# A change to a kernel

A Trainium2 kernel in Tile. Each change is traced through the code before it is run; then its result is given, and at the end why.

## The inputs

From the reference program:

~~~python
D_MODEL = 1024
BATCH = 1
SEQ = 1024
DEPTH = 1
CHUNK = 64
N_META = 16
D_MIX = D_MODEL
D_LRU = D_MIX // 2
D_ATT = D_MIX - D_LRU
N_ATT_HEADS = 4
ATT_VDIM = D_ATT // N_ATT_HEADS
ATT_QKDIM = ATT_VDIM // 2
D_QK = N_ATT_HEADS * 2 * ATT_QKDIM
ROT_DIM = ATT_QKDIM // 4
ROPE_THETA = 500000.0
N_LRU_BLOCKS = 8
LRU_BLOCK = D_LRU // N_LRU_BLOCKS
CONV_W = 4
LRU_C = 8.0
Q_BLOCK = 128
EPS = 1e-6
SUBLN_EPS = 1e-5
D_IN = 2 * D_QK + D_ATT + D_ATT + D_LRU + D_LRU
kernel_name = "hybrid_diffattn_rglru_meta_chunk_causal"
_first_inputs = setup_inputs
_narrow_inputs = setup_inputs
~~~

The reference program's inputs, by name, type and shape:

~~~text
x: float32 [1, 1024, 1024]
meta_tokens: float32 [16, 1024]
norm_w: float32 [1, 1024]
w_in: float32 [1, 1024, 3072]
conv_w: float32 [1, 4, 512]
conv_b: float32 [1, 512]
w_rgate: float32 [1, 8, 64, 64]
b_rgate: float32 [1, 512]
w_igate: float32 [1, 8, 64, 64]
b_igate: float32 [1, 512]
lru_L: float32 [1, 512]
lambda_q1: float32 [1, 64]
lambda_k1: float32 [1, 64]
lambda_q2: float32 [1, 64]
lambda_k2: float32 [1, 64]
subln_w: float32 [1, 128]
w_out: float32 [1, 1024, 1024]
final_norm_w: float32 [1024]
~~~

## The kernel

This version passes the check below.

~~~python
from contextlib import ExitStack
import numpy as np
import concourse.bass as bass
import concourse.tile as tile
from concourse import mybir
from concourse._compat import with_exitstack
F32 = mybir.dt.float32
F32R = mybir.dt.float32r
F16 = mybir.dt.float16
BF16 = mybir.dt.bfloat16
AF = mybir.ActivationFunctionType
OP = mybir.AluOpType
AX = mybir.AxisListType
P = 128
NM = 16
S = 1024
T = NM + S
D = 1024
KC = D // P
NT = S // P
NH = 4
NMAP = 8
NB = 4
LAM_INIT = 0.2
EPS = 1e-6
SUBLN_EPS = 1e-5
LOG2E = 1.4426950408889634
NEG = -3.0e38
G_XL, G_GL, G_Q, G_K, G_GA, G_V = range(6)
@with_exitstack
def hybrid_layer_kernel(ctx: ExitStack, tc: tile.TileContext, xT, x, metaT, meta, w6, nwT,
                        par, wg, lamv, subw, w_out, fnw, cosT, sinT, ident, sel, bmask, out):
    nc = tc.nc
    V, A, G, PE = nc.vector, nc.scalar, nc.gpsimd, nc.tensor
    dma = nc.sync.dma_start
    const = ctx.enter_context(tc.tile_pool(name="const", bufs=1))
    big = ctx.enter_context(tc.tile_pool(name="big", bufs=1))
    dram = ctx.enter_context(tc.tile_pool(name="dram", bufs=1, space=bass.MemoryType.DRAM))
    psS = ctx.enter_context(tc.tile_pool(name="psS", bufs=2, space=bass.MemoryType.PSUM))
    psM = ctx.enter_context(tc.tile_pool(name="psM", bufs=3, space=bass.MemoryType.PSUM))
    psO = ctx.enter_context(tc.tile_pool(name="psO", bufs=1, space=bass.MemoryType.PSUM))
    ctx.enter_context(tc.manual_schedule())
    BUFS = {"X": 16, "W": 10, "raw": 5, "work": 12, "K": 4, "V": 4}
    def slot(tag, shape, dt=F32, name=None):
        return big.tile(shape, dt, tag=tag, bufs=BUFS[tag], name=name or tag)
    def cst(shape, dt=F32, name=None):
        return const.tile(shape, dt, name=name)
    def bank(shape, dt=F32, name="psm"):
        return psM.tile(shape, dt, tag="M", name=name)
    def two_banks():
        return psS.tile([P, S], F32, tag="S", name="pss")
    bg = []
    credit = [0.0]
    def tick(us):
        credit[0] = min(credit[0] + us, 4.0)
        while bg and bg[0][0] <= credit[0]:
            c, f = bg.pop(0)
            credit[0] -= c
            if f is None:
                break
            f()
    def later(*items):
        bg.extend(items)
    def soon(*items):
        bg[0:0] = items
    CH = 1.3
    nw = cst([P, KC], name="nw")
    dma(nw, nwT)
    xs, wt = {}, {}
    f2 = {g: cst([P, KC], name=f"f2_{g}") for g in (G_Q, G_K, G_V)}
    ss = cst([P, NT + 1], name="ss")
    V.memset(ss, 1.0)
    def xk(hl, h, k):
        return xs[hl, h, k // 2][:, k % 2, :]
    def load_x(k, h):
        c = slice(h * 512, (h + 1) * 512)
        if k % 2 == 0:
            for hl in range(2):
                xs[hl, h, k // 2] = slot("X", [P, 2, 512], F32R, name="xs")
        r = slot("work", [P, 512], name="xraw")
        dma(r, xT[k * P:(k + 1) * P, c])
        hi, lo = xk(0, h, k), xk(1, h, k)
        A.activation(hi, r, AF.Copy, scale=nw[:, k:k + 1])
        V.scalar_tensor_tensor(lo, r, nw[:, k:k + 1], hi.bitcast(F32), op0=OP.mult, op1=OP.subtract)
    raws = {}
    def fetch_w(g, k):
        r = raws[g, k] = slot("raw", [P, 512], name="wraw")
        dma(r, w6[g, k * P:(k + 1) * P, :])
    def split_w(g, k):
        r = raws.pop((g, k))
        w = slot("W", [P, 2, 512], F32R, name="w")
        A.activation(w[:, 0, :], r, AF.Copy)
        if g in f2:
            A.activation(w[:, 1, :], r, AF.Square, scale=nw[:, k:k + 1], accum_out=f2[g][:, k:k + 1])
        V.tensor_tensor(w[:, 1, :], r, w[:, 0, :].bitcast(F32), op=OP.subtract)
        wt[g, k] = w
    def load_xt(t):
        n = P if t < NT else NM
        r = slot("work", [n, D], name="xt")
        dma(r, x[t * P:(t + 1) * P, :] if t < NT else meta)
        A.activation(r, r, AF.Square, accum_out=ss[:n, t:t + 1])
    def fm_step(ps, g, b, k, h):
        w = wt[g, k]
        c = slice(b * P, (b + 1) * P)
        PE.matmul(ps, w[:, 0, c], xk(0, h, k), start=(k == 0), stop=False)
        PE.matmul(ps, w[:, 0, c], xk(1, h, k), start=False, stop=False)
        PE.matmul(ps, w[:, 1, c], xk(0, h, k), start=False, stop=(k == KC - 1))
    def fm_block(g, b):
        ps = two_banks()
        for k in range(KC):
            for h in range(2):
                fm_step(ps[:, h * 512:(h + 1) * 512], g, b, k, h)
            yield ps
    def tm_step(ps, g, t, k):
        h, c = t // 4, slice(t % 4 * P, (t % 4 + 1) * P)
        w = wt[g, k]
        PE.matmul(ps, xk(0, h, k)[:, c], w[:, 0, :], start=(k == 0), stop=False)
        PE.matmul(ps, xk(1, h, k)[:, c], w[:, 0, :], start=False, stop=False)
        PE.matmul(ps, xk(0, h, k)[:, c], w[:, 1, :], start=False, stop=(k == KC - 1))
    def meta_mm(ps, g, k):
        PE.matmul(ps, xm[:, k, :], wt[g, k][:, 0, :], start=(k == 0), stop=False)
        PE.matmul(ps, xm[:, k, :], wt[g, k][:, 1, :], start=False, stop=(k == KC - 1))
    def meta_rows(ps):
        m = slot("raw", [2 * NM, 512], name="mrows")
        A.copy(m, ps)
        return m
    def meta_cols(m):
        ps = bank([P, 4, NM], name="psmc")
        for b in range(4):
            PE.matmul(ps[:, b, :], m[:, b * P:(b + 1) * P], sl[:, 0:NM], start=True, stop=True)
        mc = cst([P, 4, NM], name="mcol")
        V.tensor_copy(mc, ps)
        return mc
    def head_start(k):
        fetch_w(G_XL, k)
        split_w(G_XL, k)
        load_x(k, 0)
        load_x(k, 1)
    pxa, pxb = two_banks(), two_banks()
    px6, px7, px8 = (bank([P, 512], name="psx") for _ in range(3))
    px9 = psO.tile([P, 512], F32, tag="O", name="psx4")
    halves = [(pxa[:, 0:512], pxa[:, 512:]), (pxb[:, 0:512], pxb[:, 512:]), (px6, px7), (px8, px9)]
    for k in range(KC - 2):
        head_start(k)
        for h in range(2):
            for b in range(NB):
                fm_step(halves[b][h], G_XL, b, k, h)
        if k == 1:
            xm_raw = slot("raw", [P, KC, NM], name="xm_raw")
            dma(xm_raw, metaT)
            pr = cst([P, NB, 8], name="pr")
            dma(pr, par)
            lm = slot("raw", [P, 4, 64], name="lm")
            dma(lm, bass.AP(tensor=lamv.tensor, offset=lamv.offset, ap=[[0, P], [64, 4], [1, 64]]))
            sl = cst([32, P], name="sl")
            dma(sl, sel)
            sw8 = cst([P, 1], name="sw8")
            dma(sw8, subw)
        if k >= 2:
            load_xt(2 * k - 4)
            load_xt(2 * k - 3)
        if k == 3:
            xm = cst([P, KC, 2 * NM], F32R, name="xm")
            xmf = slot("raw", [P, KC, NM], name="xmf")
            V.tensor_tensor(xmf, xm_raw, nw.unsqueeze(2).to_broadcast([P, KC, NM]), op=OP.mult)
            V.tensor_copy(xm[:, :, 0:NM], xmf)
            V.tensor_tensor(xm[:, :, NM:], xmf, xm[:, :, 0:NM].bitcast(F32), op=OP.subtract)
            pw = cst([P, 16], name="pw")
            V.memset(pw, -0.5)
            two = cst([P, 16], name="two")
            V.memset(two, 2.0)
            e16 = cst([P, 1], name="e16")
            V.memset(e16, 2.0 ** -116)
            mone = cst([P, 1], name="mone")
            V.memset(mone, -1.0)
            V.tensor_scalar(sw8, sw8, 1.0 - LAM_INIT, None, op0=OP.mult)
            lp = slot("raw", [P, 2, 64], name="lp")
            V.tensor_tensor(lp, lm[:, 0:2, :], lm[:, 2:4, :], op=OP.mult)
            ld = cst([P, 2], name="ld")
            V.tensor_reduce(ld, lp, axis=AX.X, op=OP.add)
            V.tensor_scalar(ld, ld, LOG2E, None, op0=OP.mult)
            G.tensor_tensor(ld, two[:, 0:2], ld, op=OP.pow)
            nL = cst([P, NB], name="nL")
            V.tensor_scalar(nL, pr[:, :, 7], -1.0, None, op0=OP.mult)
            e = cst([P, NB], name="spe")
            V.tensor_tensor(e, nL, pr[:, :, 7], op=OP.min)
            V.tensor_scalar(e, e, LOG2E, None, op0=OP.mult)
            G.tensor_tensor(e, two[:, 0:NB], e, op=OP.pow)
    load_xt(NT)
    head_start(KC - 2)
    head_start(KC - 1)
    fetch_w(G_K, 0)
    fetch_w(G_K, 1)
    split_w(G_K, 0)
    fetch_w(G_K, 2)
    split_w(G_K, 1)
    fetch_w(G_K, 3)
    rstd = cst([P, NT + 1], name="rstd")
    V.tensor_scalar(ss, ss, 1.0 / D, EPS, op0=OP.mult, op1=OP.add)
    G.tensor_tensor(rstd, ss, pw[:, :NT + 1], op=OP.pow)
    r_d = dram.tile([1, T], F32, name="r_d")
    rt = r_d.tensor
    dma(bass.AP(tensor=rt, offset=r_d.offset, ap=[[1, NM], [1, 1]]), rstd[:NM, NT:NT + 1])
    dma(bass.AP(tensor=rt, offset=r_d.offset + NM, ap=[[1, P], [P, NT]]), rstd[:, 0:NT])
    Rb = slot("V", [P, T], name="Rb")
    dma(Rb, bass.AP(tensor=rt, offset=r_d.offset, ap=[[0, P], [1, T]]))
    def last_two(b):
        for k in (KC - 2, KC - 1):
            for h in range(2):
                fm_step(halves[b][h], G_XL, b, k, h)
    XL = [slot("work", [P, T], name="XL") for _ in range(NB)]
    def xl_evac(b):
        if b < 2:
            V.tensor_tensor(XL[b][:, NM:], (pxa, pxb)[b], Rb[:, NM:], op=OP.mult)
        else:
            for h in range(2):
                s = slice(NM + h * 512, NM + (h + 1) * 512)
                V.tensor_tensor(XL[b][:, s], halves[b][h], Rb[:, s], op=OP.mult)
    last_two(2)
    xl_evac(2)
    last_two(0)
    xl_evac(0)
    last_two(1)
    psmx = bank([2 * NM, 512], name="psmr")
    for k in range(6):
        meta_mm(psmx, G_XL, k)
    xl_evac(1)
    for k in range(2, 6):
        split_w(G_K, k)
        if k < 4:
            fetch_w(G_K, k + 2)
    last_two(3)
    for k in (6, 7):
        meta_mm(psmx, G_XL, k)
    mrx = meta_rows(psmx)
    xl_evac(3)
    for k in (6, 7):
        fetch_w(G_K, k)
        split_w(G_K, k)
    nlam = cst([P, 1], name="nlam")
    V.tensor_tensor(nlam, ld[:, 1:2], ld[:, 0:1], op=OP.subtract)
    V.tensor_scalar(nlam, nlam, -LAM_INIT, None, op0=OP.add)
    lnsw = cst([P, 1], name="lnsw")
    V.tensor_scalar(lnsw, nlam, -1.0, None, op0=OP.mult)
    V.tensor_tensor(lnsw, lnsw, nlam, op=OP.max)
    V.tensor_scalar(lnsw, lnsw, float(T), 1.0, op0=OP.mult, op1=OP.add)
    A.activation(lnsw, lnsw, AF.Ln)
    V.tensor_scalar(lnsw, lnsw, -1.0, 14.0 / LOG2E, op0=OP.mult, op1=OP.add)
    z = cst([P, NB], name="spz")
    V.tensor_scalar(z, e, 2.0, None, op0=OP.add)
    V.reciprocal(z, z)
    V.tensor_tensor(z, z, e, op=OP.mult)
    z2 = cst([P, NB], name="spz2")
    V.tensor_tensor(z2, z, z, op=OP.mult)
    sp4 = cst([P, NB], name="sp4")
    V.tensor_scalar(sp4, z2, 1.0 / 17, 1.0 / 15, op0=OP.mult, op1=OP.add)
    for c in (13, 11, 9, 7, 5, 3, 1):
        V.tensor_tensor(sp4, sp4, z2, op=OP.mult)
        V.tensor_scalar(sp4, sp4, 1.0 / c, None, op0=OP.add)
    V.scalar_tensor_tensor(sp4, sp4, 2.0, z, op0=OP.mult, op1=OP.mult)
    V.scalar_tensor_tensor(sp4, nL, 0.0, sp4, op0=OP.max, op1=OP.add)
    V.tensor_scalar(sp4, sp4, 4.0, None, op0=OP.mult)
    wgr = slot("V", [P, NB, 2, P], name="wgr")
    dma(wgr, wg)
    cosR = slot("K", [P, T], name="cosR")
    dma(cosR, cosT)
    sinR = slot("K", [P, T], name="sinR")
    dma(sinR, sinT)
    idf = cst([P, P], name="idf")
    dma(idf, ident)
    idh = cst([P, P], F16, name="idh")
    ones = cst([P, P], name="ones")
    V.memset(ones, 1.0)
    mask = cst([P, T], BF16, name="mask")
    def xl_meta():
        mc = meta_cols(mrx)
        for b in range(NB):
            V.tensor_tensor(XL[b][:, 0:NM], mc[:, b, :], Rb[:, 0:NM], op=OP.mult)
    sc = cst([P, 3], name="sc")
    isc = cst([P, 3], name="isc")
    def f16_scale(g):
        j = {G_Q: 0, G_K: 1, G_V: 2}[g]
        ps = bank([P, KC], name="psf")
        PE.matmul(ps, ones, f2[g], start=True, stop=True)
        f = cst([P, 1], name=f"f{g}")
        V.tensor_reduce(f, ps, axis=AX.X, op=OP.add)
        V.tensor_scalar(f, f, 2.0 ** -80, 2.0 ** -20, op0=OP.max, op1=OP.mult)
        G.tensor_tensor(sc[:, j:j + 1], f, pw[:, 0:1], op=OP.pow)
        V.reciprocal(isc[:, j:j + 1], sc[:, j:j + 1])
    lru_d = dram.tile([P, NB, 2, S], F32R, name="lru_d")
    L = [{} for _ in range(NB)]
    def lru_conv(b):
        xx = XL[b]
        def init():
            c = L[b]["c"] = slot("work", [P, T], name="xc")
            A.activation(c, xx, AF.Identity, scale=pr[:, b, 3:4], bias=pr[:, b, 4:5])
        def tap(j):
            c, o = L[b]["c"], 3 - j
            V.scalar_tensor_tensor(c[:, o:], xx[:, :T - o], pr[:, b, j:j + 1], c[:, o:],
                                   op0=OP.mult, op1=OP.add)
        later((0, init), (1.2, lambda: tap(2)), (1.2, lambda: tap(1)), (1.2, lambda: tap(0)))
    def lru_split(b):
        def hi():
            L[b]["ch"] = slot("K", [P, S], F32R, name="xch")
            L[b]["cl"] = slot("K", [P, S], F32R, name="xcl")
            A.copy(L[b]["ch"], L[b]["c"][:, NM:])
        def lo():
            V.tensor_tensor(L[b]["cl"], L[b]["c"][:, NM:], L[b]["ch"].bitcast(F32), op=OP.subtract)
        later((0, hi), (1.15, lo))
    def lru_gates(b):
        def gate(j, h):
            ch, cl = L[b]["ch"], L[b]["cl"]
            if h == 0:
                L[b]["ti"[j]] = slot("work", [P, T], name=f"gate{j}")
            r, bias = L[b]["ti"[j]], pr[:, b, 5 + j:6 + j]
            if h == 2:
                ps = bank([P, NM], name="psgm")
                PE.matmul(ps, wgr[:, b, j, :], L[b]["c"][:, 0:NM], start=True, stop=True)
                A.activation(r[:, 0:NM], ps, AF.Sigmoid, bias=bias)
                return
            ps = bank([P, 512], name="psg")
            s = slice(h * 512, (h + 1) * 512)
            PE.matmul(ps, wgh[:, b, j, :], ch[:, s], start=True, stop=False)
            PE.matmul(ps, wgh[:, b, j, :], cl[:, s], start=False, stop=False)
            PE.matmul(ps, wgl[:, b, j, :], ch[:, s], start=False, stop=True)
            A.activation(r[:, NM + h * 512:NM + (h + 1) * 512], ps, AF.Sigmoid, bias=bias)
        def tanh():
            t = L[b]["t"]
            A.activation(t, t, AF.Tanh, scale=sp4[:, b:b + 1])
            a = L[b]["a"] = slot("work", [P, T], name="a")
            A.activation(a, t, AF.Identity, bias=1.0)
        for j in range(2):
            for h in range(3):
                later((0, lambda j=j, h=h: gate(j, h)), (0, None))
        later((0, tanh))
    def lru_decay(b):
        def rec(q):
            s = slice(q * 208, (q + 1) * 208)
            V.reciprocal(L[b]["a"][:, s], L[b]["a"][:, s])
        def ic():
            V.tensor_tensor(L[b]["i"], L[b]["i"], L[b]["c"], op=OP.mult)
        later(*[(1.35, lambda q=q: rec(q)) for q in range(5)], (1.15, ic))
    def lru_scan(b):
        def root():
            A.activation(L[b]["t"], L[b]["t"], AF.Sqrt, scale=2.0 ** 116, bias=e16)
        def mult():
            t = L[b]["t"]
            V.scalar_tensor_tensor(t, t, 2.0 ** -57, L[b]["a"], op0=OP.mult, op1=OP.mult)
            A.activation(L[b]["a"], L[b]["a"], AF.Identity, scale=2.0, bias=mone)
        def drive():
            t, i = L[b]["t"], L[b]["i"]
            V.tensor_tensor(t[:, 1:], t[:, 1:], i[:, 1:], op=OP.mult)
            V.tensor_copy(t[:, 0:1], i[:, 0:1])
        def scan():
            V.tensor_tensor_scan(L[b]["i"], L[b]["a"], L[b]["t"], 0.0, op0=OP.mult, op1=OP.add)
        return [(0, root), (1.2, mult), (1.2, drive), (1.15, scan)]
    def gl_evac(b, ps):
        def scale():
            g = L[b]["g"] = slot("work", [P, S], name="gl")
            V.tensor_tensor(g, ps, Rb[:, NM:], op=OP.mult)
            sg = L[b]["s"] = slot("work", [P, S], name="gls")
            A.activation(sg, g, AF.Sigmoid)
        def silu():
            V.tensor_tensor(L[b]["g"], L[b]["g"], L[b]["s"], op=OP.mult)
        return [(1.13, scale)], [(1.13, silu)]
    def lru_out(b):
        def mul():
            g = L[b]["g"]
            V.tensor_tensor(g, g, L[b]["i"][:, NM:], op=OP.mult)
            yh = L[b]["yh"] = slot("work", [P, S], F32R, name="yh")
            A.copy(yh, g)
            nc.gpsimd.dma_start(lru_d[:, b, 0, :], yh)
        def lo():
            yl = slot("work", [P, S], F32R, name="yl")
            V.tensor_tensor(yl, L[b]["g"], L[b]["yh"].bitcast(F32), op=OP.subtract)
            nc.gpsimd.dma_start(lru_d[:, b, 1, :], yl)
        later((1.13, mul), (1.13, lo))
    qk_d = {G_Q: dram.tile([NMAP, P, S], F16, name="q_d"), G_K: dram.tile([NMAP, P, T], F16, name="k_d")}
    def qk_evac(g, b, ps):
        n0 = NM if g == G_Q else 0
        n = T - n0
        j = 0 if g == G_Q else 1
        d = qk_d[g]
        B = {}
        def rope0():
            B["f"], B["tmp"] = slot("work", [P, n], name="qk"), slot("work", [P, n], name="ropet")
            V.tensor_tensor(B["f"][:, NM - n0:], ps, cosR[:, NM:], op=OP.mult)
        def rope1(a):
            o, i = slice(a, a + 64), slice(64 - a, 128 - a)
            V.tensor_tensor(B["tmp"][o, NM - n0:], ps[i], sinR[i, NM:], op=OP.mult)
        def rope2():
            f, tmp = B["f"], B["tmp"]
            if g == G_K:
                m = kst["mc"]
                V.tensor_tensor(f[:, 0:NM], m[:, 0, :], cosR[:, 0:NM], op=OP.mult)
                for a in (0, 64):
                    o, i = slice(a, a + 64), slice(64 - a, 128 - a)
                    V.tensor_tensor(tmp[o, 0:NM], m[i, 0, :], sinR[i, 0:NM], op=OP.mult)
            V.tensor_tensor(f, f, tmp, op=OP.add)
        def scale():
            f = B["f"] = slot("work", [P, n], name="qk")
            V.tensor_tensor(f[:, NM - n0:], ps, Rb[:, NM:], op=OP.mult)
            if g == G_K:
                V.tensor_tensor(f[:, 0:NM], kst["mc"][:, b, :], Rb[:, 0:NM], op=OP.mult)
        def store(hl, o):
            if b == 0:
                for half in range(2):
                    nc.gpsimd.dma_start(d[:, hl * 64 + half * 8:hl * 64 + half * 8 + 8, :],
                                        o[half * 64:(half + 1) * 64, :])
            else:
                r0 = hl * 64 + 16 * b
                nc.gpsimd.dma_start(d[:, r0:r0 + 16, :], o)
        def hi():
            h = B["h"] = slot("work", [P, n], F16, name="f16h")
            A.activation(h, B["f"], AF.Copy, scale=sc[:, j:j + 1])
            store(0, h)
        def lo():
            o = slot("work", [P, n], F16, name="f16l")
            V.scalar_tensor_tensor(o, B["f"], sc[:, j:j + 1], B["h"], op0=OP.mult, op1=OP.subtract)
            store(1, o)
        if b == 0:
            first = [(1.15, rope0), (1.15, lambda: rope1(0)), (1.15, lambda: rope1(64))]
            if g == G_K:
                first.append((0.2, k_meta))
            first.append((1.15, rope2))
        else:
            first = [(1.15, scale)]
        return first + [(0, hi), (1.2, lo)]
    kst = {}
    def k_meta():
        ps = bank([P, 4, NM], name="psmc")
        m = kst["rows"]
        for b in range(4):
            PE.matmul(ps[:, b, :], m[:, b * P:(b + 1) * P], sl[:, 0:NM], start=True, stop=True)
        kst["mc"] = cst([P, 4, NM], name="mcol")
        V.tensor_copy(kst["mc"], ps)
    def tables():
        V.tensor_tensor(cosR, cosR, Rb, op=OP.mult)
        V.tensor_tensor(sinR, sinR, Rb, op=OP.mult)
    def gate_weights():
        nonlocal wgh, wgl
        wgh = slot("V", [P, NB, 2, P], F32R, name="wgh")
        wgl = slot("V", [P, NB, 2, P], F32R, name="wgl")
        A.copy(wgh, wgr)
        V.tensor_tensor(wgl, wgr, wgh.bitcast(F32), op=OP.subtract)
        V.tensor_copy(idh, idf)
    def masks():
        V.memset(mask, 0.0)
        V.memset(mask[0:64, T - 64:], NEG)
    def run_group(g, nxt, evac):
        plan = {}
        for k in range(KC):
            at = 16 + 5 + 2 * k if k < 2 else 24 + k - 2
            plan.setdefault(at, []).append((0.6, lambda k=k: split_w(nxt, k)))
            plan.setdefault(at - 3, []).append((0, lambda k=k: fetch_w(nxt, k)))
        n = 0
        for b in range(4):
            for ps in fm_block(g, b):
                soon(*plan.get(n, []))
                n += 1
                tick(CH)
            evac(b, ps)
    wgh = wgl = None
    later((0.6, xl_meta), (2.3, tables), (1.15, gate_weights))
    lru_conv(0)
    lru_split(0)
    lru_conv(1)
    lru_gates(0)
    later((0.6, masks))
    lru_split(1)
    lru_conv(2)
    lru_decay(0)
    lru_gates(1)
    lru_split(2)
    lru_conv(3)
    lru_decay(1)
    later(*lru_scan(0))
    later(*lru_scan(1))
    def k_evac(b, ps):
        if b == 0:
            f16_scale(G_K)
            psm = bank([2 * NM, 512], name="psmr")
            for k in range(KC):
                meta_mm(psm, G_K, k)
            kst["rows"] = meta_rows(psm)
        soon(*qk_evac(G_K, b, ps))
    run_group(G_K, G_GL, k_evac)
    def g_evac(b, ps):
        first, second = gl_evac(b, ps)
        soon(*first)
        bg[min(len(bg), 3):min(len(bg), 3)] = second
        if b == 0:
            lru_out(0)
            lru_gates(2)
            lru_split(3)
        if b == 1:
            lru_out(1)
            lru_decay(2)
            lru_gates(3)
            later(*lru_scan(2))
        if b == 2:
            lru_out(2)
            lru_decay(3)
            later(*lru_scan(3))
        if b == 3:
            lru_out(3)
    run_group(G_GL, G_Q, g_evac)
    def q_evac(b, ps):
        if b == 0:
            f16_scale(G_Q)
        soon(*qk_evac(G_Q, b, ps))
    run_group(G_Q, G_V, q_evac)
    K = []
    def load_k():
        for m in range(0, NMAP, 2):
            kt = slot("K", [P, 2, T], F16, name="kst")
            dma(kt, qk_d[G_K][m:m + 2].rearrange("m p t -> p m t"))
            K.extend([kt[:, 0, :], kt[:, 1, :]])
    esc = cst([P, 1], name="esc")
    nesc = cst([P, 1], name="nesc")
    rsv = cst([P, NT + 1], name="rsv")
    vt = {}
    def v_tile(t):
        ps = bank([P, 512], name="psv")
        for k in range(KC):
            tm_step(ps, G_V, t, k)
            if k % 2 and k < KC - 1:
                yield
        if t // 2 not in vt:
            vt[t // 2] = slot("V", [P, 2, 2, 512], F16, name="v")
        d = vt[t // 2]
        A.activation(d[:, t % 2, 0, :], ps, AF.Copy, scale=rsv[:, t:t + 1])
        V.scalar_tensor_tensor(d[:, t % 2, 1, :], ps, rsv[:, t:t + 1], d[:, t % 2, 0, :],
                               op0=OP.mult, op1=OP.subtract)
        yield
    ga_d = dram.tile([NT, P, 512], F32, name="ga_d")
    def ga_tile(t):
        ps = bank([P, 512], name="psga")
        for k in range(KC):
            tm_step(ps, G_GA, t, k)
            if k % 2 and k < KC - 1:
                yield
        g = slot("raw", [P, 512], name="ga")
        A.activation(g, ps, AF.Copy, scale=rstd[:, t:t + 1])
        nc.gpsimd.dma_start(ga_d[t], g)
        yield
    gates = {}
    def silu_gates(t):
        g = slot("W", [P, 2, NH, P], name="gate")
        sg = slot("W", [P, 2, NH, P], name="gsig")
        dma(g, ga_d[t - 1:t + 1].rearrange("t p (h d) -> p t h d", h=NH))
        A.activation(sg, g, AF.Sigmoid)
        V.tensor_tensor(g, g, sg, op=OP.mult)
        gates[t], gates[t - 1] = g[:, 1], g[:, 0]
    vm = cst([P, 2, 512], F16, name="vm")
    def v_meta():
        ps = bank([2 * NM, 512], name="psmr")
        for k in range(KC):
            meta_mm(ps, G_V, k)
            if k % 4 == 3:
                yield
        m = meta_rows(ps)
        bm = slot("raw", [P, 512], name="bm")
        dma(bm, bmask)
        yield
        ps1 = bank([P, 1], name="psvr")
        PE.matmul(ps1, sl[0:NM, :], rsv[0:NM, NT:NT + 1], start=True, stop=True)
        rr = cst([P, 1], name="rr")
        V.tensor_copy(rr, ps1)
        ps = bank([P, 512], name="psvm")
        PE.matmul(ps, sl, m, start=True, stop=True)
        V.scalar_tensor_tensor(bm, ps, rr, bm, op0=OP.mult, op1=OP.mult)
        V.tensor_copy(vm[:, 0, :], bm)
        V.tensor_tensor(vm[:, 1, :], bm, vm[:, 0, :], op=OP.subtract)
        yield
    QT = {}
    def load_q(i):
        q = slot("work", [P, 2, NMAP, P], F16, name="qt")
        c = slice(i * P, (i + 1) * P)
        d = qk_d[G_Q]
        dma(q[:, 0], d[:, :, c].rearrange("m p t -> p m t"))
        dma(q[0:64, 1], d[:, 64:128, c].rearrange("m p t -> p m t"))
        dma(q[64:128, 1], d[:, 0:64, c].rearrange("m p t -> p m t"))
        QT[i] = q
    st = {}
    order = [(i, h) for i in range(NT - 1, -1, -1) for h in range(NH)]
    def begin(i):
        n = NM + P * (i + 1)
        d = st[i] = dict(n=n, k0=NM if n > 1024 else 0,
                         sm=cst([P, 2, NH], name=f"sums{i}"), mx=cst([P, 2, NH], name=f"mx{i}"),
                         rec=cst([P, 2, NH], name=f"rec{i}"),
                         wm=const.tile([P, 2, NH, NM], F16, tag="wm", bufs=3, name="wm"),
                         e={}, w={}, wT={})
        if d["k0"]:
            pm = bank([P, NMAP, NM], name="pssm")
            q = QT[i]
            for m in range(NMAP):
                PE.matmul(pm[:, m, :], q[:, 0, m, :], K[m][:, 0:NM], start=True, stop=False)
                PE.matmul(pm[:, m, :], q[:, 1, m, :], K[m][:, 0:NM], start=False, stop=True)
            sme = cst([P, NMAP, NM], name="sme")
            V.tensor_copy(sme, pm)
            m2 = cst([P, NMAP], name="m2")
            V.tensor_reduce(m2, sme, axis=AX.X, op=OP.max)
            d["sme"], d["m2"] = sme, m2
    def scores(i, h, a):
        d = st[i]
        n, k0, q, m = d["n"], d["k0"], QT[i], 2 * h + a
        ps = two_banks()
        for s0 in range(0, n - k0, 512):
            s1 = min(s0 + 512, n - k0)
            PE.matmul(ps[:, s0:s1], q[:, 0, m, :], K[m][:, k0 + s0:k0 + s1], start=True, stop=False)
            PE.matmul(ps[:, s0:s1], q[:, 1, m, :], K[m][:, k0 + s0:k0 + s1], start=False, stop=True)
        e = slot("work", [P, T], name="e")
        mx = d["mx"][:, a, h:h + 1]
        V.tensor_tensor_reduce(out=e[:, k0:n], in0=ps[:, 0:n - k0], in1=mask[:, T - n + k0:],
                               op0=OP.add, op1=OP.max, scale=1.0, scalar=NEG, accum_out=mx)
        if k0:
            V.tensor_copy(e[:, 0:NM], d["sme"][:, m, :])
            V.tensor_tensor(mx, mx, d["m2"][:, m:m + 1], op=OP.max)
        V.tensor_scalar(mx, mx, nesc, lnsw, op0=OP.mult, op1=OP.add)
        A.activation(e[:, 0:n], e[:, 0:n], AF.Exp, scale=esc, bias=mx, accum_out=d["sm"][:, a, h:h + 1])
        d["e"][h, a] = e
    def combine(i, h):
        d = st[i]
        n = d["n"]
        e0, e1 = d["e"][h, 0], d["e"][h, 1]
        V.reciprocal(d["rec"][:, :, h], d["sm"][:, :, h])
        rat = d["mx"][:, 1, h:h + 1]
        V.scalar_tensor_tensor(rat, d["rec"][:, 1, h:h + 1], nlam, d["sm"][:, 0, h:h + 1],
                               op0=OP.mult, op1=OP.mult)
        V.scalar_tensor_tensor(e0[:, 0:n], e1[:, 0:n], rat, e0[:, 0:n], op0=OP.mult, op1=OP.add)
    def halve(i, h):
        d = st[i]
        n, e0 = d["n"], d["e"][h, 0]
        w = slot("work", [P, 2, T], F16, name="w16")
        V.tensor_copy(w[:, 0, 0:n], e0[:, 0:n])
        V.tensor_tensor(w[:, 1, 0:n], e0[:, 0:n], w[:, 0, 0:n], op=OP.subtract)
        G.tensor_copy(d["wm"][:, :, h, :], w[:, :, 0:NM])
        d["w"][h] = w
    def transposes(i, h, hl):
        d = st[i]
        w, nb = d["w"][h], i + 1
        if hl == 0:
            d["wT"][h] = slot("work", [P, 2, NT, P], F16, name="wT")
        pt = bank([P, 1024], F16, name="pt")
        for b in range(nb):
            PE.transpose(pt[:, b * P:(b + 1) * P], w[:, hl, NM + b * P:NM + (b + 1) * P], idh)
        A.copy(d["wT"][h][:, hl].rearrange("p b q -> p (b q)")[:, 0:nb * P], pt[:, 0:nb * P])
    def weighted(i, h):
        d = st[i]
        nb = i + 1
        if h == 0:
            d["O"] = psO.tile([P, 512], F32, tag="O", name="O")
        O, wT = d["O"], d["wT"][h]
        c = slice(h * P, (h + 1) * P)
        for b in range(nb):
            v = vt[b // 2]
            PE.matmul(O[:, c], wT[:, 0, b, :], v[:, b % 2, 0, c], start=(b == 0 and h == 0), stop=False)
            PE.matmul(O[:, c], wT[:, 0, b, :], v[:, b % 2, 1, c], start=False, stop=False)
            PE.matmul(O[:, c], wT[:, 1, b, :], v[:, b % 2, 0, c], start=False, stop=False)
    def meta_t(i):
        d = st[i]
        pt = bank([P, P], F16, name="ptm")
        PE.transpose(pt, d["wm"].rearrange("p a h k -> p (a h k)"), idh)
        d["mT"] = const.tile([P, P], F16, tag="mT", bufs=2, name="mT")
        A.copy(d["mT"], pt)
    def meta_weighted(i):
        d = st[i]
        O, mT = d["O"], d["mT"]
        PE.matmul(O, mT, vm[:, 0, :], start=False, stop=False)
        PE.matmul(O, mT, vm[:, 1, :], start=False, stop=True)
    def finish(i):
        d = st[i]
        O = d["O"]
        r0 = d["rec"][:, 0, :]
        V.tensor_scalar(r0, r0, isc[:, 2:3], None, op0=OP.mult)
        o = slot("raw", [P, NH, P], name="o")
        A.copy(o.rearrange("p h d -> p (h d)"), O)
        so = d["sm"][:, 0, :]
        sq = const.tile([P, P], F32, tag="sq", bufs=1, name="sq")
        for h in range(NH):
            A.activation(sq, o[:, h, :], AF.Square, scale=r0[:, h:h + 1], accum_out=so[:, h:h + 1])
        V.tensor_scalar(so, so, 1.0 / P, SUBLN_EPS, op0=OP.mult, op1=OP.add)
        G.tensor_tensor(so, so, pw[:, 0:NH], op=OP.pow)
        d["o"] = o
    def gate_o(i):
        d = st[i]
        o, r0, g = d["o"], d["rec"][:, 0, :], gates[i]
        V.tensor_tensor(r0, r0, d["sm"][:, 0, :], op=OP.mult)
        for h in range(NH):
            V.scalar_tensor_tensor(o[:, h, :], o[:, h, :], r0[:, h:h + 1], g[:, h, :],
                                   op0=OP.mult, op1=OP.mult)
    def o_t(i):
        d = st[i]
        pa = bank([P, NH, P], name="pa")
        for h in range(NH):
            PE.transpose(pa[:, h, :], d["o"][:, h, :], idf)
        at = slot("W", [P, 2, NH, P], F32R, name="at")
        A.copy(at[:, 0], pa)
        V.tensor_tensor(at[:, 1], pa, at[:, 0].bitcast(F32), op=OP.subtract)
        d["at"] = at
    wo = {}
    def load_wo(k):
        r = slot("W", [P, D], name="woraw")
        dma(r, w_out[k * P:(k + 1) * P, :])
        h = slot("X", [P, D], F32R, name="woh")
        l = slot("X", [P, D], F32R, name="wol")
        wo[k] = (h, l)
        if k < NH:
            A.activation(h, r, AF.Copy, scale=sw8)
            V.scalar_tensor_tensor(l, r, sw8, h.bitcast(F32), op0=OP.mult, op1=OP.subtract)
        else:
            A.copy(h, r)
            V.tensor_tensor(l, r, h.bitcast(F32), op=OP.subtract)
    fn = []
    s2 = cst([P, NT, 2], name="s2")
    V.memset(s2, 0.0)
    def proj_loads(i):
        d = st[i]
        d["lr"] = slot("W", [P, NB, 2, P], F32R, name="lr")
        nc.gpsimd.dma_start(d["lr"], lru_d[:, :, :, i * P:(i + 1) * P])
        d["xr"] = slot("W", [P, D], name="xres")
        dma(d["xr"], x[i * P:(i + 1) * P, :])
    def out_proj(i):
        d = st[i]
        at, lr, xr = d["at"], d["lr"], d["xr"]
        for hf in range(2):
            s = slice(hf * 512, (hf + 1) * 512)
            ps = bank([P, 512], name="pso")
            for n, k in enumerate(list(range(NH, KC)) + list(range(NH))):
                if k < NH:
                    lh, ll = at[:, 0, k, :], at[:, 1, k, :]
                else:
                    lh, ll = lr[:, k - NH, 0, :], lr[:, k - NH, 1, :]
                wh, wl = wo[k]
                PE.matmul(ps, lh, wh[:, s], start=(n == 0), stop=False)
                PE.matmul(ps, ll, wh[:, s], start=False, stop=False)
                PE.matmul(ps, lh, wl[:, s], start=False, stop=(n == KC - 1))
                if n % 2 and n < KC - 1:
                    yield
            V.tensor_tensor(xr[:, s], xr[:, s], ps, op=OP.add)
            A.activation(ps, xr[:, s], AF.Square, accum_out=s2[:, i, hf:hf + 1])
            if hf == 0:
                yield
        t = s2[:, i, 0:1]
        V.tensor_tensor(t, t, s2[:, i, 1:2], op=OP.add)
        V.tensor_scalar(t, t, 1.0 / D, EPS, op0=OP.mult, op1=OP.add)
        G.tensor_tensor(t, t, pw[:, 0:1], op=OP.pow)
        for hf in range(2):
            s = slice(hf * 512, (hf + 1) * 512)
            V.scalar_tensor_tensor(xr[:, s], xr[:, s], t, fn[hf], op0=OP.mult, op1=OP.mult)
            dma(out[i * P:(i + 1) * P, s], xr[:, s])
        yield
    fill = []
    def run_fill(n):
        while n > 0 and fill:
            try:
                next(fill[0])
                tick(CH)
                n -= 1
            except StopIteration:
                fill.pop(0)
    def scales():
        f16_scale(G_V)
        V.tensor_tensor(esc, isc[:, 0:1], isc[:, 1:2], op=OP.mult)
        V.tensor_scalar(esc, esc, 0.125, None, op0=OP.mult)
        V.tensor_scalar(nesc, esc, -1.0, None, op0=OP.mult)
        V.tensor_scalar(rsv, rstd, sc[:, 2:3], None, op0=OP.mult)
    def ga_split(k):
        split_w(G_GA, k)
        if k < 6:
            fetch_w(G_GA, k + 2)
    def last_v(t):
        fetch_w(G_GA, 0)
        fetch_w(G_GA, 1)
        n = 0
        for _ in v_tile(t):
            yield
            for k in (2 * n, 2 * n + 1):
                soon((0.6, lambda k=k: ga_split(k)))
            n += 1
    for t in range(NT - 1):
        fill.append(v_tile(t))
    fill.append(v_meta())
    fill.append(last_v(NT - 1))
    for t in range(NT - 1, -1, -1):
        fill.append(ga_tile(t))
    run_fill(2)
    load_k()
    scales()
    run_fill(3)
    load_q(NT - 1)
    run_fill(5)
    NS = len(order)
    PF = [9, 8, 9] + [5] * 5 + [4] * 3 + [3] * 40
    PROJ = 11
    ready, gated = [], []
    for s in range(NS + 8):
        n = PF[s]
        f1, f2_, f3 = (n + 2) // 3, (n + 1) // 3, n // 3
        cur = order[s] if s < NS else None
        com = order[s - 1] if 0 <= s - 1 < NS else None
        tra = order[s - 2] if 0 <= s - 2 < NS else None
        wei = order[s - 3] if 0 <= s - 3 < NS else None
        if s == PROJ:
            for k in (0, 1, 2, 3):
                load_wo(k)
            for hf in range(2):
                fn.append(slot("raw", [P, 512], name="fn"))
                dma(fn[hf], bass.AP(tensor=fnw.tensor, offset=fnw.offset + hf * 512, ap=[[0, P], [1, 512]]))
        if cur:
            i, h = cur
            if h == 0:
                begin(i)
            scores(i, h, 0)
            if h == 1 and i > 0:
                load_q(i - 1)
        run_fill(f1)
        if tra:
            transposes(*tra, 0)
        if com:
            combine(*com)
        if cur:
            scores(i, h, 1)
        run_fill(f2_)
        if tra:
            transposes(*tra, 1)
        if com:
            halve(*com)
        run_fill(f3)
        if gated:
            j = gated.pop(0)
            o_t(j)
            fill.append(out_proj(j))
        if ready and (s >= PROJ or gates.get(ready[0])):
            j = ready.pop(0)
            proj_loads(j)
            gate_o(j)
            gated.append(j)
        if wei:
            weighted(*wei)
            if wei[1] == NH - 1:
                meta_weighted(wei[0])
                finish(wei[0])
                ready.append(wei[0])
            elif wei[1] == NH - 2:
                meta_t(wei[0])
        if s == PROJ - 3:
            silu_gates(7)
            for k in (4, 5, 6, 7):
                later((1.2, lambda k=k: load_wo(k)))
        if s == PROJ:
            silu_gates(5)
        if s == PROJ + 8:
            silu_gates(3)
            silu_gates(1)
    run_fill(1000)
_INS = ["xT", "x", "metaT", "meta", "w6", "nwT", "par", "wg", "lamv", "subw", "w_out", "fnw",
        "cosT", "sinT", "ident", "sel", "bmask"]
def _layout(i):
    f = np.float32
    a = {k: np.asarray(v) for k, v in i.items()}
    x = a["x"][0]
    meta = a["meta_tokens"]
    w = a["w_in"][0]
    perm = [m * 64 + half * 8 + j for half in range(2) for m in range(NMAP) for j in range(8)]
    perm += [m * 64 + 16 * b + j for b in range(1, 4) for m in range(NMAP) for j in range(16)]
    perm = np.array(perm)
    cols = [w[:, 2048:2560], w[:, 2560:3072], w[:, 0:512][:, perm], w[:, 512:1024][:, perm],
            w[:, 1536:2048], w[:, 1024:1536]]
    par = np.concatenate([a["conv_w"][0], a["conv_b"], a["b_rgate"], a["b_igate"], a["lru_L"]], 0)
    par = par.reshape(8, NB, P).transpose(2, 1, 0)
    wg = np.zeros((P, NB, 2, P), f)
    for n in range(8):
        b, o = n // 2, (n % 2) * 64
        wg[o:o + 64, b, 0, o:o + 64] = a["w_rgate"][0, n]
        wg[o:o + 64, b, 1, o:o + 64] = a["w_igate"][0, n]
    inv = np.power(np.float64(500000.0), -np.arange(0, 16, 2) / 16).astype(f)
    ang = (np.arange(T, dtype=f)[:, None] * inv[None, :]).astype(np.float64)
    row = np.arange(P) % 8
    cosT = np.cos(ang).astype(f).T[row]
    sinT = np.sin(ang).astype(f).T[row]
    sinT = np.concatenate([sinT[:64], -sinT[64:]], 0)
    r = np.arange(P)
    sel = (np.arange(32)[:, None] % NM == r[None, :] % NM).astype(f)
    bmask = ((r[:, None] % 64) // NM == np.arange(512)[None, :] // P).astype(f)
    return dict(
        xT=x.T, x=x, metaT=meta.T.reshape(KC, P, NM).transpose(1, 0, 2), meta=meta,
        w6=np.stack(cols), nwT=a["norm_w"][0].reshape(KC, P).T, par=par, wg=wg,
        lamv=np.concatenate([a["lambda_q1"], a["lambda_q2"], a["lambda_k1"], a["lambda_k2"]], 0),
        subw=a["subln_w"][0].reshape(P, 1), w_out=a["w_out"][0], fnw=a["final_norm_w"],
        cosT=cosT, sinT=sinT, ident=np.eye(P, dtype=f), sel=sel, bmask=bmask)
def kernel(**inputs):
    import concourse.bacc as bacc
    from concourse.bass_utils import run_bass_kernel_spmd
    arrs = _layout(inputs)
    nc = bacc.Bacc("TRN2", target_bir_lowering=False, num_devices=1)
    arrays, args = {}, []
    for name in _INS:
        a = np.ascontiguousarray(arrs[name])
        arrays[f"in_{name}_dram"] = a
        args.append(nc.dram_tensor(f"in_{name}_dram", a.shape, mybir.dt.from_np(a.dtype),
                                   kind="ExternalInput").ap())
    args.append(nc.dram_tensor("out_0_dram", (S, D), F32, kind="ExternalOutput").ap())
    with tile.TileContext(nc) as tc:
        hybrid_layer_kernel(tc, *args)
    r = run_bass_kernel_spmd(nc, [arrays], core_ids=[0])
    return r.results[0]["out_0_dram"].reshape(1, S, D)
~~~

## The check

Each version is built for the chip and then run in the instruction-level simulator with its race detector on. The run must end, and the outputs must be finite and agree with the reference within bounds. A version can fail by a data race, a semaphore race, a deadlock, NaN or inf, wrong values, a read of memory that it has not written, or a refusal by the build. The simulator fills memory that was never written with NaN and refuses most reads of bytes that still belong to an earlier tile. Tile gives a tile its slot at its first write; tiles of one tag take their slots in the order in which the code first writes them, while other ready work may be reordered; a deadlock over slots is found when the kernel is built. The race detector takes semaphore waits and drains, with what follows from them, as order. Queue order serves between TensorE's matmuls and transposes, except in the row-tile case below; on another engine it does not order a compute instruction's write after an earlier compute instruction's read, whatever the distance. It also counts as data races, when nothing orders them, two engines on one PSUM bank and 32-partition quadrant, reads included; two matmuls from different row tiles of one tiling mode into one bank and quadrant; and two Pool instructions in which different Q7 cores both read or both write the same 16 partitions, the cores being counted from each operand's start partition. A wait on an engine's compute instruction covers its earlier compute instructions. Most reads of SBUF or PSUM bytes last written under another tensor's name are refused, padding included.

## Change 1, to the kernel above

~~~diff
--- before.py
+++ after.py
@@ -40,7 +40,7 @@
     psM = ctx.enter_context(tc.tile_pool(name="psM", bufs=3, space=bass.MemoryType.PSUM))
     psO = ctx.enter_context(tc.tile_pool(name="psO", bufs=1, space=bass.MemoryType.PSUM))
     ctx.enter_context(tc.manual_schedule())
-    BUFS = {"X": 16, "W": 10, "raw": 5, "work": 12, "K": 4, "V": 4}
+    BUFS = {"X": 16, "W": 10, "raw": 6, "work": 12, "K": 4, "V": 4}
     def slot(tag, shape, dt=F32, name=None):
         return big.tile(shape, dt, tag=tag, bufs=BUFS[tag], name=name or tag)
     def cst(shape, dt=F32, name=None):
@@ -51,7 +51,13 @@
         return psS.tile([P, S], F32, tag="S", name="pss")
     bg = []
     credit = [0.0]
+    chains = []
+    def chain(g):
+        chains.append(g)
     def tick(us):
+        for g in list(chains):
+            if next(g, "end") == "end":
+                chains.remove(g)
         credit[0] = min(credit[0] + us, 4.0)
         while bg and bg[0][0] <= credit[0]:
             c, f = bg.pop(0)
@@ -421,7 +427,7 @@
         if b == 0:
             first = [(1.15, rope0), (1.15, lambda: rope1(0)), (1.15, lambda: rope1(64))]
             if g == G_K:
-                first.append((0.2, k_meta))
+                first += [(0, None), (0.2, k_meta)]
             first.append((1.15, rope2))
         else:
             first = [(1.15, scale)]
@@ -452,7 +458,7 @@
         for k in range(KC):
             at = 16 + 5 + 2 * k if k < 2 else 24 + k - 2
             plan.setdefault(at, []).append((0.6, lambda k=k: split_w(nxt, k)))
-            plan.setdefault(at - 3, []).append((0, lambda k=k: fetch_w(nxt, k)))
+            plan.setdefault(at - 5, []).append((0, lambda k=k: fetch_w(nxt, k)))
         n = 0
         for b in range(4):
             for ps in fm_block(g, b):
@@ -543,15 +549,29 @@
         g = slot("raw", [P, 512], name="ga")
         A.activation(g, ps, AF.Copy, scale=rstd[:, t:t + 1])
         nc.gpsimd.dma_start(ga_d[t], g)
+        ga_done.append(t)
         yield
     gates = {}
-    def silu_gates(t):
-        g = slot("W", [P, 2, NH, P], name="gate")
-        sg = slot("W", [P, 2, NH, P], name="gsig")
-        dma(g, ga_d[t - 1:t + 1].rearrange("t p (h d) -> p t h d", h=NH))
-        A.activation(sg, g, AF.Sigmoid)
-        V.tensor_tensor(g, g, sg, op=OP.mult)
-        gates[t], gates[t - 1] = g[:, 1], g[:, 0]
+    ga_done = []
+    def silu_gates(ts):
+        while len(ga_done) < NT:
+            yield
+        gs = []
+        for t in ts:
+            g = slot("W", [P, 2, NH, P], name="gate")
+            dma(g, ga_d[t - 1:t + 1].rearrange("t p (h d) -> p t h d", h=NH))
+            gs.append(g)
+        for _ in range(4):
+            yield
+        sgs = []
+        for g in gs:
+            sg = slot("W", [P, 2, NH, P], name="gsig")
+            A.activation(sg, g, AF.Sigmoid)
+            sgs.append(sg)
+        yield
+        for t, g, sg in zip(ts, gs, sgs):
+            V.tensor_tensor(g, g, sg, op=OP.mult)
+            gates[t], gates[t - 1] = g[:, 1], g[:, 0]
     vm = cst([P, 2, 512], F16, name="vm")
     def v_meta():
         ps = bank([2 * NM, 512], name="psmr")
@@ -562,6 +582,8 @@
         m = meta_rows(ps)
         bm = slot("raw", [P, 512], name="bm")
         dma(bm, bmask)
+        yield
+        yield
         yield
         ps1 = bank([P, 1], name="psvr")
         PE.matmul(ps1, sl[0:NM, :], rsv[0:NM, NT:NT + 1], start=True, stop=True)
@@ -597,7 +619,7 @@
             for m in range(NMAP):
                 PE.matmul(pm[:, m, :], q[:, 0, m, :], K[m][:, 0:NM], start=True, stop=False)
                 PE.matmul(pm[:, m, :], q[:, 1, m, :], K[m][:, 0:NM], start=False, stop=True)
-            sme = cst([P, NMAP, NM], name="sme")
+            sme = slot("raw", [P, NMAP, NM], name="sme")
             V.tensor_copy(sme, pm)
             m2 = cst([P, NMAP], name="m2")
             V.tensor_reduce(m2, sme, axis=AX.X, op=OP.max)
@@ -676,43 +698,59 @@
         V.tensor_scalar(r0, r0, isc[:, 2:3], None, op0=OP.mult)
         o = slot("raw", [P, NH, P], name="o")
         A.copy(o.rearrange("p h d -> p (h d)"), O)
+        yield
         so = d["sm"][:, 0, :]
-        sq = const.tile([P, P], F32, tag="sq", bufs=1, name="sq")
+        sq = const.tile([P, P], BF16, tag="sq", bufs=1, name="sq")
         for h in range(NH):
             A.activation(sq, o[:, h, :], AF.Square, scale=r0[:, h:h + 1], accum_out=so[:, h:h + 1])
+        yield
+        yield
         V.tensor_scalar(so, so, 1.0 / P, SUBLN_EPS, op0=OP.mult, op1=OP.add)
         G.tensor_tensor(so, so, pw[:, 0:NH], op=OP.pow)
-        d["o"] = o
-    def gate_o(i):
-        d = st[i]
-        o, r0, g = d["o"], d["rec"][:, 0, :], gates[i]
-        V.tensor_tensor(r0, r0, d["sm"][:, 0, :], op=OP.mult)
+        yield
+        while i not in gates:
+            yield
+        g = gates[i]
+        V.tensor_tensor(r0, r0, so, op=OP.mult)
         for h in range(NH):
             V.scalar_tensor_tensor(o[:, h, :], o[:, h, :], r0[:, h:h + 1], g[:, h, :],
                                    op0=OP.mult, op1=OP.mult)
-    def o_t(i):
-        d = st[i]
+        while len(wo) < KC or len(in_proj) >= 2:
+            yield
+        in_proj.append(i)
+        proj_loads(i)
+        yield
         pa = bank([P, NH, P], name="pa")
         for h in range(NH):
-            PE.transpose(pa[:, h, :], d["o"][:, h, :], idf)
+            PE.transpose(pa[:, h, :], o[:, h, :], idf)
         at = slot("W", [P, 2, NH, P], F32R, name="at")
         A.copy(at[:, 0], pa)
         V.tensor_tensor(at[:, 1], pa, at[:, 0].bitcast(F32), op=OP.subtract)
         d["at"] = at
+        yield
+        fill.append(out_proj(i))
     wo = {}
-    def load_wo(k):
-        r = slot("W", [P, D], name="woraw")
-        dma(r, w_out[k * P:(k + 1) * P, :])
-        h = slot("X", [P, D], F32R, name="woh")
-        l = slot("X", [P, D], F32R, name="wol")
-        wo[k] = (h, l)
-        if k < NH:
-            A.activation(h, r, AF.Copy, scale=sw8)
-            V.scalar_tensor_tensor(l, r, sw8, h.bitcast(F32), op0=OP.mult, op1=OP.subtract)
-        else:
-            A.copy(h, r)
-            V.tensor_tensor(l, r, h.bitcast(F32), op=OP.subtract)
+    def load_wo(ks, need):
+        while len(ga_done) < need:
+            yield
+        for k in ks:
+            r = slot("W", [P, D], name="woraw")
+            dma(r, w_out[k * P:(k + 1) * P, :])
+            yield
+            yield
+            h = slot("X", [P, D], F32R, name="woh")
+            l = slot("X", [P, D], F32R, name="wol")
+            wo[k] = (h, l)
+            if k < NH:
+                A.activation(h, r, AF.Copy, scale=sw8)
+                yield
+                V.scalar_tensor_tensor(l, r, sw8, h.bitcast(F32), op0=OP.mult, op1=OP.subtract)
+            else:
+                A.copy(h, r)
+                yield
+                V.tensor_tensor(l, r, h.bitcast(F32), op=OP.subtract)
     fn = []
+    in_proj = []
     s2 = cst([P, NT, 2], name="s2")
     V.memset(s2, 0.0)
     def proj_loads(i):
@@ -742,15 +780,20 @@
             A.activation(ps, xr[:, s], AF.Square, accum_out=s2[:, i, hf:hf + 1])
             if hf == 0:
                 yield
-        t = s2[:, i, 0:1]
+        chain(final_norm(i))
+        yield
+    def final_norm(i):
+        xr, t = st[i]["xr"], s2[:, i, 0:1]
         V.tensor_tensor(t, t, s2[:, i, 1:2], op=OP.add)
         V.tensor_scalar(t, t, 1.0 / D, EPS, op0=OP.mult, op1=OP.add)
         G.tensor_tensor(t, t, pw[:, 0:1], op=OP.pow)
+        yield
         for hf in range(2):
             s = slice(hf * 512, (hf + 1) * 512)
             V.scalar_tensor_tensor(xr[:, s], xr[:, s], t, fn[hf], op0=OP.mult, op1=OP.mult)
-            dma(out[i * P:(i + 1) * P, s], xr[:, s])
-        yield
+        yield
+        dma(out[i * P:(i + 1) * P, :], xr)
+        in_proj.remove(i)
     fill = []
     def run_fill(n):
         while n > 0 and fill:
@@ -787,33 +830,38 @@
         fill.append(ga_tile(t))
     run_fill(2)
     load_k()
+    run_fill(1)
     scales()
-    run_fill(3)
     load_q(NT - 1)
-    run_fill(5)
+    run_fill(9)
     NS = len(order)
-    PF = [9, 8, 9] + [5] * 5 + [4] * 3 + [3] * 40
+    PF = [8, 8, 9] + [5] * 5 + [4] * 3 + [3] * 40
     PROJ = 11
-    ready, gated = [], []
-    for s in range(NS + 8):
+    for s in range(NS + 4):
         n = PF[s]
         f1, f2_, f3 = (n + 2) // 3, (n + 1) // 3, n // 3
         cur = order[s] if s < NS else None
         com = order[s - 1] if 0 <= s - 1 < NS else None
         tra = order[s - 2] if 0 <= s - 2 < NS else None
         wei = order[s - 3] if 0 <= s - 3 < NS else None
+        if s == PROJ - 3:
+            chain(load_wo((4, 5, 6, 7), 4))
+        if s == PROJ - 1:
+            chain(silu_gates((7, 5)))
         if s == PROJ:
-            for k in (0, 1, 2, 3):
-                load_wo(k)
+            chain(load_wo((0, 2), NT))
+            chain(load_wo((1, 3), NT))
             for hf in range(2):
                 fn.append(slot("raw", [P, 512], name="fn"))
                 dma(fn[hf], bass.AP(tensor=fnw.tensor, offset=fnw.offset + hf * 512, ap=[[0, P], [1, 512]]))
+        if s == PROJ + 8:
+            chain(silu_gates((3, 1)))
         if cur:
             i, h = cur
             if h == 0:
                 begin(i)
             scores(i, h, 0)
-            if h == 1 and i > 0:
+            if h == 0 and i > 0:
                 load_q(i - 1)
         run_fill(f1)
         if tra:
@@ -828,33 +876,18 @@
         if com:
             halve(*com)
         run_fill(f3)
-        if gated:
-            j = gated.pop(0)
-            o_t(j)
-            fill.append(out_proj(j))
-        if ready and (s >= PROJ or gates.get(ready[0])):
-            j = ready.pop(0)
-            proj_loads(j)
-            gate_o(j)
-            gated.append(j)
+        tick(0)
         if wei:
             weighted(*wei)
             if wei[1] == NH - 1:
                 meta_weighted(wei[0])
-                finish(wei[0])
-                ready.append(wei[0])
+                chain(finish(wei[0]))
             elif wei[1] == NH - 2:
                 meta_t(wei[0])
-        if s == PROJ - 3:
-            silu_gates(7)
-            for k in (4, 5, 6, 7):
-                later((1.2, lambda k=k: load_wo(k)))
-        if s == PROJ:
-            silu_gates(5)
-        if s == PROJ + 8:
-            silu_gates(3)
-            silu_gates(1)
-    run_fill(1000)
+    while fill or chains:
+        run_fill(1)
+        if not fill:
+            tick(0)
 _INS = ["xT", "x", "metaT", "meta", "w6", "nwT", "par", "wg", "lamv", "subw", "w_out", "fnw",
         "cosT", "sinT", "ident", "sel", "bmask"]
 def _layout(i):
~~~

### Trace

1. The hunks, in order.
- `"raw"` goes from 5 to 6 slots in SBUF pool `big`.
- `chains` and `chain` are added; `tick` advances every chain by one step.
- A break item `(0, None)` precedes `k_meta`.
- `fetch_w` in `run_group` moves from `at - 3` to `at - 5`; tag raw.
- `ga_tile` records `ga_done`; `silu_gates` becomes a generator over two pairs; tag W, DRAM `ga_d`.
- `v_meta` gets two more yields; raw tiles `mrows`, `bm`.
- `sme` moves from `const` to tag raw.
- `finish` absorbs `gate_o`, `proj_loads`, `o_t`; `sq` becomes BF16; psO `O`, psM `pa`.
- `load_wo` becomes a generator; tags W, X; dict `wo`.
- `final_norm` splits off, with one output DMA; `in_proj`.
- The pre-loop fills, `PF[0]`, loop length, chain launches, `load_q` at `h == 0` and the drain loop change.

2. SBUF. A raw slot is [P,512] fp32, 2048 B. Pool `big` per partition: X 16×4096 = 65536; W 10×4096 = 40960; raw 6×2048 = 12288; work 12×4160 = 49920; K 4×4160 = 16640; V 4×4160 = 16640. Sum 201984. In `const`: idf 512, idh 256, ones 512, mask 2080, vm 2048, xm 1024, sl 512, wm 768, mT 512, mcol up to 512, sq 256, plus about 60 small tiles at 32 B or more, about 2.2 KiB. Total near 213,200 B. The Trainium skill, "SBUF — State Buffer", gives about 208 KiB (212,992 B) usable. The estimate lies on the limit, and tag sharing among `cst` tiles makes it inexact. Net growth is +2048 −512 (`sme`) −256 (`sq`) = +1280 B. The two savings reduce the growth but do not settle it; a refusal for space stays possible.

3. Raw during `run_group`. Splits at n = 21, 23, 24..29; fetches now at 16, 18, 19..24. Live `wraw` tiles: k0 from 16 to 21, k1 18 to 23, k2 19 to 24, k3 20 to 25, k4 21 to 26, k5 22 to 27. At n = 22, k1..k5 are live: 5. At n = 23, `plan[23]` lists split k1 before fetch k6. At n = 21, split k0 precedes fetch k4. The peak is 5, or 6 if a split lags; `soon` puts later items in front, so a deferred split can be overtaken by one fetch. `mrx` and `kst["rows"]` are consumed by n of about 12. A fetch that waits for a slot waits on a split whose W slot depends only on earlier matmuls. No cycle forms within 6 slots.

4. `rsv` before its first read. Each `v_tile` yields at k = 1, 3, 5 and after evacuation. `run_fill(2)` and `run_fill(1)` take three yields, reaching k = 5 of tile 0. `scales()` then writes `rsv` before the fourth `next`, which traces `scale=rsv[:, t:t + 1]`. The write comes first. Are G_V weights split when `tm_step` looks up `wt[G_V, k]`? The splits were queued at n ≤ 29 at the front of `bg`, and k = 6, 7 are needed only in the fourth step. `load_k` keeps its place.

5. Fill count. Items: v0..v6 28 steps, `v_meta` 2+3+1 = 6, `last_v` 4, ga 32: 70 in all. Pre-loop: 12. Cumulative after s = 0..9: 20, 28, 37, 42, 47, 52, 57, 62, 66, 70; these are s0 20, s1 28, s2 37, s3 42, s4 47, s5 52, s6 57, s7 62, s8 66, s9 70. `weighted(7,0)` at the end of s3 needs v7, done at step 38: present. `vm` is done at step 34, before `meta_weighted` at s6. Step 39 is the first ga step and needs `wt[G_GA,0..1]`. `last_v` queues splits after each of its 4 yields; the last pair is queued on the StopIteration call just before step 39. With `soon` and credit 1.3 per tick, two 0.6 items run per tick. The order within a pair is reversed (2n+1 first), and both fetches exist from the previous pair. Splits 6, 7 run in the tick of step 39, before k = 6 at step 42.

6. PSUM tile `O` (psO, one slot). `chain(finish(7))` is queued at the end of s6. `weighted(6,0)` allocates the next `O` at the end of s7. The new `tick(0)` before `if wei:` guarantees one chain step, which traces `A.copy(o..., O)`. The read is therefore traced before the reallocation. `finish` binds `O` at its first step, from its own `st[i]`.

7. `wo[k] = (h, l)` is set before the write of `l`, which follows a yield. Can `out_proj` read `l` early? `finish` leaves `while len(wo) < KC`, yields, does the transposes, yields, then appends `out_proj`: two ticks later. The write of `l` comes one tick after `wo[k]` is set. Written before read.

8. X slots. `load_wo((4,5,6,7), 4)` starts at s8, with `ga_done` = 7 at step 66, so the h = 1 tiles are free: 8 slots for 8 tiles. The (0,2) and (1,3) chains start at s11 after all ga tiles, taking the h = 0 slots. Allocation matches release.

9. W slots. Eight G_GA weights live until step 70, leaving 2 for `woraw` at s8 and s9; one is live at a time. From s10: gates 2 + up to 3 `woraw` = 5, then gates 2 + gsig 2 + 2 `woraw` = 6. Projection: two tiles × (lr, xr, at) = 6 plus gate tiles. At s19: gate pair 5 still serves tile 4 (finish chained at s18); pair 7 is free after tile 6. New gate 2 + gsig 2, old gate 1, projections up to 6: 11 against 10. Is that reached? `out_proj` takes 8 fill steps, about 3 s-steps. Tile 7 starts near s13, tile 6 runs to about s18, tile 5 about s18 to s21, tile 4 enters when tile 6 leaves. Gate 5's reader for tile 4 is traced at tick 5 of `finish(4)`; the gsig tiles at tick 5 of `silu_gates`, after it in chain order, and tile 4's `at` comes later. So at the gsig writes: gate 2 + gsig 2 + tile 5's 3 + tile 4's 2 = 9, with gate 5's readers already traced. Then `at` arrives in the same tick as the multiplies, ahead of them: 10. It fits exactly.

10. Raw late. `sme` exists only for i = 7 (n = 1040), s0 to s3, alongside `mrows`, `bm` and `wraw` tiles: sme, mrows, bm, then up to 4 `wraw` after `bm` is consumed: 5. Later: fn 2, and `o` tiles held until their transposes: o7, o6, o5 at most 3, giving 5. Within 6.

11. Work slots. `load_q` one step earlier puts two `qt` tiles live for longer: qt 2, e up to 3, w 2, wT 2 = 9 of 12, with the LRU tiles drained before attention.

12. `sq` in BF16 is an SBUF output never read; the accumulator `so` stays fp32. The Trainium skill, "ScalarE activation tables: per-element evaluation and per-set limits", says the accumulator adds fp32 results, so the values hold. `so` overwrites `sm[:,0]` after all `combine` reads, as `finish` follows them. `final_norm` reads `fn` loaded at s11 and both `s2` halves. The drain loop runs until `fill` and `chains` are empty; the loop's last `wei` is at s = 34, inside `NS + 4`.

13. Weighing. No certain fault was found. The possible ones are SBUF space (step 2), met first at build, and the exact fit of W (step 9). The riskiest new access is the deferred read of `O`, closed by `tick(0)` before `weighted`. The forecast is a pass.

Verdict before the run: it passes the check (chance of passing: 62 in 100).

### Result

The version passed the check.

## Why change 1 passed

A near version deadlocked:

~~~text
DeadlockException: Deadlock detected!
Tile gate_3628 (needed by I-3629, InstDMACopy from kernel.py::562) is waiting for a slot of tag 'W' of pool 'big' (bufs=10); all of that tag's slots are held by at_3546, at_3554, gate_2973, gate_3626, lr_3474, lr_3478, lr_3619, xres_3476, xres_3480, xres_3621.
Tile pt_3701 (needed by I-3702, InstMatmult from kernel.py::669) is waiting for a slot of tag 'M' of pool 'psM' (bufs=3); all of that tag's slots are held by pa_3665, pso_3658, pt_3679.
If the tiles on a line above must be live at the same time, raise bufs= for their tag or give some of them another tag.
  line 935, in kernel: with tile.TileContext(nc) as tc:
~~~

From that version to this one:

~~~diff
--- before.py
+++ after.py
@@ -716,6 +716,7 @@
             V.scalar_tensor_tensor(o[:, h, :], o[:, h, :], r0[:, h:h + 1], g[:, h, :],
                                    op0=OP.mult, op1=OP.mult)
-        while len(wo) < KC:
+        while len(wo) < KC or len(in_proj) >= 2:
             yield
+        in_proj.append(i)
         proj_loads(i)
         yield
@@ -750,4 +751,5 @@
                 V.tensor_tensor(l, r, h.bitcast(F32), op=OP.subtract)
     fn = []
+    in_proj = []
     s2 = cst([P, NT, 2], name="s2")
     V.memset(s2, 0.0)
@@ -792,4 +794,5 @@
         yield
         dma(out[i * P:(i + 1) * P, :], xr)
+        in_proj.remove(i)
     fill = []
     def run_fill(n):
~~~

The tight place is tag W (10 slots) at `s == PROJ + 8`, s = 19. From s = 10 to s = 19 `fill` is empty, so chains advance only on `tick(0)`, once per s. `len(wo)` reaches `KC` at s = 16. Tiles 7 and 6 both run `proj_loads` at s = 17 and write `at` at s = 18.

Without the cap, `finish(5)` runs `proj_loads` at s = 19, just before `silu_gates((3, 1))`. The message lists that state: 2 `at`, 3 `lr`, 3 `xres` and 2 gates, 10 slots. gate_2973 is likely the pair that tile 4 has not yet read. gate_3628 finds no slot. By the stated Tile rule, tiles of one tag are first written in code order, so the third `at` waits behind gate_3628. That likely pins pa_3665 and starves tag M, where pt_3701 waits.

The code closes this with `while len(wo) < KC or len(in_proj) >= 2`, released by `in_proj.remove(i)` after the output DMA. At s = 19, W holds 6 + 3 gates = 9. At s = 20, `finish(4)` reads the old gate earlier in the tick that writes both `gsig` tiles, giving 6 + 2 + 2 = 10. The chip was not run.

The trace in hindsight. Step 9 decided it, but on a wrong timeline. It assumed two projecting tiles without quoting `len(in_proj) >= 2`.

False in step 9: "Tile 7 starts near s13". Tiles 7 and 6 load at s17, and `out_proj(7)` first runs at s20. So "tile 6 runs to about s18, tile 5 about s18 to s21" is false too: the cap holds tile 5 until s23. Also false: "tile 5's 3 + tile 4's 2 = 9". At the `gsig` writes it is tiles 7 and 6 with 3 each, plus 2 gates and 2 `gsig`: 10. Nor does tile 4's `at` arrive "in the same tick as the multiplies": the cap holds tile 4 until s25.

False in step 10: "up to 4 `wraw`". Each `ga_split` consumes one before fetching one, so 2.

Step 2's `const` total was a guess. Step 13 ranked the read of `O` riskiest; the near run points to W. The result settles SBUF space and the W fit.

To carry over. When stages become generators advanced by `tick`, count the ticks each loop trip really gives, including trips where `fill` is empty. Then list the live tiles of each shared tag at the trip where stalled chains resume together, and find the line that caps them.
